# A change to a kernel

A Trainium2 kernel in raw Bass. Each change is traced through the code before it is run; then its result is given, and at the end why.

## The inputs

From the reference program:

~~~python
D_MODEL = 1024
BATCH = 1
SEQ = 512
DEPTH = 2
DEC_BATCH = 8
DEC_SEQ = 4
PAST_LEN = 256
PAGE_SIZE = 128
N_A = DEPTH // 2
N_B = DEPTH - N_A
RWKV_HEAD = 64
RWKV_H = D_MODEL // RWKV_HEAD
LORA_DECAY = 64
LORA_A = 64
LORA_V = 32
LORA_G = 160
GN_EPS = 64e-5
N_HEADS = 16
HEAD_DIM = 64
N_KV = 4
GROUP = N_HEADS // N_KV
CMP_STRIDE = 16
CMP_LEN = 2 * CMP_STRIDE
CMP_HID = 2 * HEAD_DIM
SEL_BLOCK = 64
N_SEL = 16
WINDOW = 512
Q_BLOCK = 64
QROW_BUDGET = 256
D_FF = 2816
RMS_EPS = 1e-6
NEG_INF = -1e30
FORCED_SCORE = 1e4
kernel_name = 'yoco_rwkv7_nsa_macaron_step'
RWKV_PARAMS = ('rw_mu', 'rw_w_rkv', 'rw_w0', 'rw_w1', 'rw_w2', 'rw_a0', 'rw_a1', 'rw_a2',
               'rw_g1', 'rw_g2', 'rw_k_k', 'rw_k_a', 'rw_r_k', 'rw_lnx_w', 'rw_lnx_b', 'rw_w_o')
~~~

The reference program's inputs, by name, type and shape:

~~~text
x_prompt: float32 [1, 512, 1024]
x_sample: float32 [8, 4, 1024]
cache_cs: float32 [20, 128, 4, 4, 64]
cache_win: float32 [8, 256, 2, 4, 64]
state_shift: float32 [1, 8, 1024]
state_wkv: float32 [1, 8, 16, 64, 64]
page_table: int32 [8, 2]
norm_g: float32 [2, 3, 1024]
ffn_w_in: float32 [2, 2, 1024, 5632]
ffn_w_out: float32 [2, 2, 2816, 1024]
rw_mu: float32 [1, 6, 1024]
rw_w_rkv: float32 [1, 3, 1024, 1024]
rw_w0: float32 [1, 1024]
rw_w1: float32 [1, 1024, 64]
rw_w2: float32 [1, 64, 1024]
rw_a0: float32 [1, 1024]
rw_a1: float32 [1, 1024, 64]
rw_a2: float32 [1, 64, 1024]
rw_g1: float32 [1, 1024, 160]
rw_g2: float32 [1, 160, 1024]
rw_k_k: float32 [1, 1024]
rw_k_a: float32 [1, 1024]
rw_r_k: float32 [1, 16, 64]
rw_lnx_w: float32 [1, 1024]
rw_lnx_b: float32 [1, 1024]
rw_w_o: float32 [1, 1024, 1024]
rw_v0: float32 [0, 1024]
rw_v1: float32 [0, 1024, 32]
rw_v2: float32 [0, 32, 1024]
kv_norm_g: float32 [1024]
kv_w: float32 [1024, 1536]
cmp_pos: float32 [2, 32, 64]
cmp_w1: float32 [2, 2048, 128]
cmp_w2: float32 [2, 128, 64]
b_w_in: float32 [1, 1024, 1072]
b_w_o: float32 [1, 1024, 1024]
final_g: float32 [1024]
~~~

## The kernel

This version passes the check below. Parts that the changes do not touch are left out, as marked.

~~~python
import math
from contextlib import ExitStack
import numpy as np
import concourse.bass as bass
from concourse import mybir
F32 = mybir.dt.float32
F32R = mybir.dt.float32r
I32 = mybir.dt.int32
ALU = mybir.AluOpType
ACT = mybir.ActivationFunctionType
AX = mybir.AxisListType.X
P = 128
D = 1024
DT = D // P
SEQ, DEC_B, DEC_T = 512, 8, 4
TOK = SEQ + DEC_B * DEC_T
# ... lines 17 to 19 left out
FTA = 12
FTB = FT - FTA
NH, HD, NKV = 16, 64, 4
PAST, PAGE = 256, 128
NPG = PAST // PAGE
CH = 64
NCMP = SEQ // 16
# ... lines 27 to 31 left out
SLOT = DT * TOK
# ... lines 33 to 37 left out
HH = 3 * SLOT
HL = HH + FTA * TOK
# ... lines 40 to 57 left out
VTOK = KEYS + 4 * TOK
ATAB = VTOK + 2560
KSLC_C, VSLC_C, VWIN_C = XH, XH + 4096, XR
QT = XR + SLOT
ATT = QT + SLOT
SBUF, PTB0 = ATT, ATT + 3168
# ... lines 64 to 82 left out
C_ID, C_ONE, C_BLK, C_HSEL, C_RESET = 0, 128, 256, 384, 512
# ... lines 84 to 93 left out
T_D0, T_DC, T_DH, T_DD = 0, 512, 640, 640 + 1280
T_PT2 = T_DD + 1024
LEVELS_P, LEVELS_D = (2, 4, 8, 16, 32), (2,)
def head_of(i, par):
    return (2 * (i // 4) + par) * 4 + i % 4
SLOPES = [float(np.exp2(np.float32(-8.0 * (h + 1) / NH))) for h in range(NH)]
def constants():
# ... lines 101 to 108 left out
    c[:, C_HSEL:C_HSEL + DT * NH] = hs.reshape(P, -1)
# ... lines 110 to 117 left out
    for n, m in enumerate(mp):
# ... lines 119 to 123 left out
    for n, m in enumerate(md):
# ... lines 125 to 127 left out
    expand = np.zeros((NH, DT, P), np.float32)
    for h in range(NH):
# ... lines 130 to 132 left out
    att = np.zeros((P, T_PT2), np.float32)
    att[:, T_D0:T_D0 + SEQ] = np.where(d0 <= 0, d0, NEG)
    dc = (16 * np.arange(NCMP)[None, None, :] + 31) - (P * np.arange(4)[None, :, None] + p[:, :, None])
    att[:, T_DC:T_DC + P] = np.where(dc <= 0, dc, NEG).reshape(P, P)
    j, h, tt = np.arange(P) // 64, (np.arange(P) % 64) // DEC_T, np.arange(P) % DEC_T
    slope = np.array(SLOPES, np.float32)[h][:, None]
# ... lines 139 to 150 left out
    att[:, T_DD:T_DD + 768] = dd.reshape(P, 768)
    att[:, T_DD + 768:T_DD + 1024] = (np.arange(PAST)[None, :] - pos) * slope
    valid = (np.arange(P) >= 31).astype(np.float32)[:, None]
    return c, expand.reshape(NH, D), att, valid
class Steps:
    def __init__(self, engine, sem):
        self.engine, self.sem, self.n = engine, sem, 0
# ... lines 158 to 161 left out
    def wait(self, n=None):
        self.engine.wait_ge(self.sem, self.n if n is None else n)
def program(nc, I, O):
    with ExitStack() as ctx:
# ... lines 166 to 170 left out
        arena = sb("arena", [P, ARENA])
# ... lines 172 to 177 left out
        hh, hl = split_at("hh", HH, FTA, TOK), split_at("hl", HL, FTA, TOK)
# ... lines 179 to 186 left out
        pst = ctx.enter_context(nc.psum_tensor("banks", [P, 8, 512], F32))
        def ar(off, *shape, p0=0, p1=P):
            n = 1
            for x in shape:
                n *= x
            v = arena[p0:p1, off:off + n]
            if len(shape) == 2:
                v = v.rearrange("p (a b) -> p a b", a=shape[0])
            elif len(shape) == 3:
                v = v.rearrange("p (a b c) -> p a b c", a=shape[0], b=shape[1])
            elif len(shape) == 4:
                v = v.rearrange("p (a b c d) -> p a b c d", a=shape[0], b=shape[1], c=shape[2])
            return v
        hT, xn = ar(H0, DT, TOK), ar(XN, DT, TOK)
        xr = ar(XR, DT, TOK)
        ident = const[:, C_ID:C_ID + P]
        ones = const[:, C_ONE:C_ONE + P]
        blk = const[:, C_BLK:C_BLK + P]
        hsel = const[:, C_HSEL:C_HSEL + DT * NH].rearrange("p (f h) -> p f h", f=DT)
# ... lines 206 to 218 left out
        w_w2, w_a2 = ar(LORA + 2304, D, p1=64), ar(LORA + 3328, D, p1=64)
        gs = ar(GS, 2, TOK)
        shift0 = ar(SHIFT0, DT, DEC_B)
        w_g2a, w_g2b = ar(G2, D), ar(G2 + 1024, D, p1=32)
        expand = ar(G2 + 1024, D, p0=32, p1=48)
        bc = ar(BC, TOK, p0=32, p1=48)
# ... lines 225 to 229 left out
        um = ar(CHB + 7 * 1024, 2, 2, 512, p1=32)
# ... lines 231 to 237 left out
        cpos = ar(CSM + 1280, 2, 32, p1=64)
        cw2 = ar(CSM + 1344, 2, HD)
        cred = ar(CSM + 1472, 2, P, p1=64)
        ctmp = ar(CSM + 1728, 32, P, p1=64)
        kcmp = ar(TAIL, 2, 160)
        vcmp_p, vcmp_d = ar(TAIL + 320, 256, p1=32), ar(TAIL + 576, 256)
        v_slc, v_win, v_new = ar(VTOK, 4, 256), ar(VTOK + 1024, 4, 256), ar(VTOK + 2048, 2, 256, p1=32)
# ... lines 245 to 256 stand in the diff
        multiplied = [sem("slot0_multiplied"), sem("slot1_multiplied")]
        taken = [sem("set0_taken"), sem("set1_taken")]
        w_hi = [sem("slot0_high"), sem("slot1_high")]
        w_split = [sem("slot0_split"), sem("slot1_split")]
        gate_done = [sem("gate0_done"), sem("gate1_done")]
# ... lines 262 to 289 left out
        table_in, caches_in, vwin_in, att_in = sem("table_in"), sem("caches_in"), sem("vwin_in"), sem("att_in")
        vt_mm, vt_ev = sem("vt_mm"), sem("vt_ev")
        gate_w_in, gate_mm, gate_sig, gate_tr, gates_done, gates_d_out, gates_d_in = (
            sem("gate_w_in"), sem("gate_mm"), sem("gate_sig"), sem("gate_tr"), sem("gates_done"),
            sem("gates_d_out"), sem("gates_d_in"))
        bias_ready, gates_s = sem("bias_ready"), sem("gates_s")
        score_mm, score_taken, negmax, exp_done, p_ready = (
            sem("score_mm"), sem("score_taken"), sem("negmax"), sem("exp_done"), sem("p_ready"))
        turned, turn_taken, o_mm, o_taken = sem("turned"), sem("turn_taken"), sem("o_mm"), sem("o_taken")
# ... lines 299 to 304 left out
        def _(sp):
            def stream(name, src):
                k0, n, _ = STAGES[name]
                with sp.Fori(0, n) as i:
                    for s in range(2):
                        sp.wait_ge(multiplied[s], i + k0)
                        sp.dma_start(raw[:, s, :], src[bass.ds(2 * i + s, 1)].rearrange("o p c -> p (o c)"))\
                            .then_inc(landed[s], 16)
            def stream_split(name, src, c0=0):
                k0, n, ks = STAGES[name]
                cols = cols_of(name)
                with sp.Fori(0, n) as i:
                    for s in range(2):
                        sp.wait_ge(w_split[s], i + ks)
                        sp.dma_start(raw[:, s, 0:cols],
                                     src[bass.ds(2 * i + s, 1)].rearrange("o p c -> p (o c)")[:, c0:c0 + cols])\
# ... lines 321 to 353 left out
        def _(pe):
# ... lines 355 to 367 left out
            def times(bank, s, tile, ah, al, start, stop):
                w = slice(tile * P, (tile + 1) * P)
                for wt, a, first, last in ((wh, ah, start, False), (wh, al, False, False), (wl, ah, False, stop)):
                    for half in range(2):
                        ins = mm(pst[:, bank + half, 0:HALF], wt[:, s, w], a[:, half * HALF:(half + 1) * HALF],
# ... lines 373 to 528 left out
            for u in range(5):
# ... lines 530 to 555 left out
                if u < 4:
                    for q in range(2):
                        t0 = u * P + 64 * q
                        turns = 2 * u + q
                        pe.wait_ge(st_ready, turns + 1)
# ... lines 561 to 568 left out
                        pe.wait_ge(pe_order, turns + 1)
# ... lines 570 to 608 left out
                else:
# ... lines 610 to 626 left out
                    for ft in range(DT):
                        last = pe.transpose(buf[0:32, ft * P:(ft + 1) * P], y0[:, ft, 0, :], ident)
# ... lines 629 to 631 left out
                    for h in range(NH):
# ... lines 633 to 638 left out
                    for h in range(NH):
# ... lines 640 to 716 left out
            for n, (src, tl) in enumerate([(8, t) for t in range(4)] + [(10, t) for t in range(4)]
# ... lines 718 to 722 left out
                for p in range(2):
                    last = pe.transpose(pst[0:m, b, p * P:(p + 1) * P], kvT[:, src + p, tl * P:tl * P + m],
                                        ident)
# ... lines 726 to 741 left out
            for tl in range(5):
                m = P if tl < 4 else 32
                last = pe.transpose(pst[0:m, 2, tl * 48:tl * 48 + 48], gT[:, tl * P:tl * P + m],
                                    ident[0:48, 0:48])
# ... lines 746 to 748 left out
            def scores(e):
                i, p, qt = e // 8, e // 4 % 2, e % 4
                f = slice(64 * p, 64 * p + 64)
                nk = P * (qt + 1)
                q = qT[f, i, qt * P:(qt + 1) * P]
                if e >= 2:
                    pe.wait_ge(score_taken, 3 * (e - 1))
                mm(pst[:, 2 * (e % 2), 0:nk], q, kslc[f, i // 4, 0:nk], start=True, stop=True)
                mm(pst[:, 2 * (e % 2) + 1, 0:nk], q, kwin[f, i // 4, 0:nk], start=True, stop=True)
# ... lines 758 to 784 stand in the diff
                    mm(out, v_slc[:, x, c], pt[:, x, :], start=(x == 0), stop=False)
                for x in range(qt + 1):
# ... lines 787 to 799 stand in the diff
            pe.wait_ge(o_taken, 16)
            for u in range(4):
                ee = E + u
                pe.wait_ge(score_taken, 3 * E + 2 * u)
                for j in range(2):
                    b = 2 * u + j
                    r = slice(64 * j, 64 * j + 64)
                    for out, src in ((pst[r, 0, 0:128], lambda x: kcmp[:, x, 32:160]),
# ... lines 808 to 810 left out
                                      lambda x: kslc_c[:, 2 * b:2 * b + 2, x, :]),
                                     (pst[r, 1, 256:512], lambda x: kwin_c[:, b, x, :])):
                        for x in range(2):
                            last = mm(out, qbd[:, x, b, :], src(x), start=(x == 0), stop=(x == 1))
                last.then_inc(score_mm, 1)
# ... lines 816 to 823 stand in the diff
                    b = 2 * u + j
                    for x in range(2):
                        c, rows = slice(x * P, (x + 1) * P), slice(64 * j + 32 * x, 64 * j + 32 * x + 32)
                        o = (b * 2 + x) * 32
                        out = pst[:, 5, o:o + 32]
                        mm(out, vcmp_d[:, c], pt[:, 0, rows], start=True, stop=False)
                        for pg in range(NPG):
                            mm(out, vslc_c[:, 2 * b + pg, c], pt[:, 1 + pg, rows], start=False, stop=False)
                            mm(out, vwin_c[:, 2 * b + pg, c], pt[:, 3 + pg, rows], start=False, stop=False)
                        mm(out, v_new[:, 0, c], pt[0:32, 5, rows], start=False, stop=False)
                        last = mm(out, v_new[:, 1, c], pt[0:32, 6, rows], start=False, stop=True)
                last.then_inc(o_mm, 1)
            pe.wait_ge(o_taken, 20)
# ... lines 837 to 841 left out
        def _(act):
            def split(name, i, s):
# ... lines 844 to 847 left out
                act.activation(wh[:, s, 0:cols], raw[:, s, 0:cols], ACT.Copy).then_inc(w_hi[s], 1)
# ... lines 849 to 871 left out
            def norm(n, splits):
                act.wait_ge(sum_done, n + 1)
                act.activation(halves(sg[:, 0, :]), bank2(0), ACT.Sqrt, bias=eps[:], scale=1.0 / D)\
                   .then_inc(root_done, 1)
                if splits is not None:
                    for ft in range(DT):
                        act.wait_ge(xr_done, splits * DT + ft + 1)
                        act.activation(xh[:, ft, :], xr[:, ft, :], ACT.Copy).then_inc(xh_done, 1)
            def ffn(f, n, following=None):
                def hidden(name, before):
                    k0 = STAGES[name][0]
                    def finish(i, s):
# ... lines 884 to 887 left out
                        act.activation(hh[:, bass.ds(2 * i + s, 1), :].rearrange("p o c -> p (o c)"),
                                       sg[:, s, :], ACT.Copy).then_inc(hid_hi[s], 1)
# ... lines 890 to 918 left out
            for n, (fn, out) in enumerate(((ACT.Tanh, sg[0:64, 0, :]), (ACT.Copy, sg[0:64, 1, :]),
# ... lines 920 to 926 left out
            for ft in range(DT):
                e = ft % 2
                act.wait_ge(lw_mm, ft + 1)
                act.activation(halves(sigw[:, ft, :]), bank2(4 * e), ACT.Sigmoid, bias=par(Q_W0, ft))\
                   .then_inc(lw_sig, 1)
                act.activation(halves(a_t[:, ft, :]), bank2(4 * e + 2), ACT.Sigmoid, bias=par(Q_A0, ft))\
                   .then_inc(lw_sig, 1)
            k0, pairs, _ = STAGES["v"]
            for n in range(2 * pairs):
                s = n % 2
                act.wait_ge(multiplied[s], k0 + n // 2 + 1)
                for m in range(2):
                    ins = act.activation(halves(t_v[:, 2 * n + m, :]), bank2(4 * s + 2 * m), ACT.Copy)
                ins.then_inc(taken[s], 1)
            k0 = STAGES["rk"][0]
            for m in range(DT):
# ... lines 943 to 951 left out
                act.activation(halves(KR), bank2(2), ACT.Copy)
                act.activation(halves(RR), bank2(0), ACT.Copy).then_inc(taken[s], 1)
# ... lines 954 to 956 left out
            act.activation(halves(bc), pst[32:48, 6:8, 0:HALF], ACT.Copy).then_inc(bonus_done, 1)
# ... lines 958 to 960 left out
            for u in range(5):
                n = P if u < 4 else 32
                levels = LEVELS_P if u < 4 else LEVELS_D
                for b, dst in ((0, V_), (1, B_), (2, K_)):
                    act.activation(dst[0:n], flat(empty(b)[0:n]), ACT.Copy).then_inc(emptied[b], 1)
                skip(3, 0, 1, 2, 3)
                for x in range(len(levels)):
                    if u < 4:
                        act.activation(PP, flat(empty(0)), ACT.Copy).then_inc(emptied[0], 1)
                    else:
                        src = flat(empty(0)[0:32]).rearrange("p (a c) -> p a c", a=NH)[:, :, 0:32]
                        act.activation(PP[0:32].rearrange("p (a c) -> p a c", a=NH)[:, :, 0:32], src, ACT.Copy)\
                           .then_inc(emptied[0], 1)
                    skip(*((1, 2) if x < len(levels) - 1 else (2,)))
                if u < 4:
                    for q in range(2):
                        r = slice(64 * q, 64 * q + 64)
                        act.activation(PP[r], flat(empty(3)[r]), ACT.Copy).then_inc(emptied[3], 1)
                        act.activation(UU[r], flat(empty(0)[r]), ACT.Copy).then_inc(emptied[0], 1)
                        t0 = u * P + 64 * q
                        buf = empty(1)
                        for p in range(2):
                            f = slice(64 * p, 64 * p + 64)
                            ins = act.activation(t_r[f, :, t0:t0 + 64],
                                                 buf[f, p, :].rearrange("p (f t) -> p f t", f=DT), ACT.Copy)
                        ins.then_inc(emptied[1], 1)
                        skip(2)
                else:
                    act.activation(PP[0:32], flat(empty(3)[0:32]), ACT.Copy).then_inc(emptied[3], 1)
                    buf = empty(1)
                    for p in range(2):
                        f = slice(64 * p, 64 * p + 64)
                        ins = act.activation(y0[f].rearrange("p f x t -> p (f x t)"), buf[f, p, :], ACT.Copy)
                    ins.then_inc(emptied[1], 1)
                    skip(0)
                    act.activation(UU[0:32], flat(empty(2)[0:32]), ACT.Copy).then_inc(emptied[2], 1)
# ... lines 997 to 1013 left out
            for n in range(2 * pairs):
                s = n % 2
                act.wait_ge(multiplied[s], k0 + n // 2 + 1)
                for m in range(2):
                    ins = act.activation(halves(kvT[:, 2 * n + m, :]), bank2(4 * s + 2 * m), ACT.Copy)
# ... lines 1019 to 1021 left out
            act.activation(cmpT[:, :, :, 0:SEQ].rearrange("p a b c -> p (a b) c"), kvT[:, 4:8, 0:SEQ], ACT.Copy)\
               .then_inc(kv_done, 1)
            act.wait_ge(cmp_mm, 1)
            act.activation(cbias[:, 0:2], pst[:, 4, 0:2], ACT.Copy).then_inc(cmp_ev, 1)
            act.wait_ge(cmp_ev, 1)
            act.wait_ge(chid_zero, 1)
            for kv in range(2):
                act.wait_ge(cmp_mm, 2 + kv)
                for p in range(2):
                    act.activation(chid[:, 2 * kv + p, :, 0:NBLK],
                                   pst[:, 2 * kv + p, 0:2 * NBLK].rearrange("p (x n) -> p x n", x=2),
                                   ACT.Gelu_apprx_tanh, bias=cbias[:, kv:kv + 1]).then_inc(cmp_ev, 1)
            act.wait_ge(cmp_mm, 4)
            act.activation(kcmp, pst[:, 5, 0:320].rearrange("p (x n) -> p x n", x=2), ACT.Copy).then_inc(cmp_ev, 1)
            act.activation(vcmp_p, pst[0:32, 6, 0:256], ACT.Copy).then_inc(cmp_ev, 1)
            act.activation(vcmp_d, pst[:, 7, 0:256], ACT.Copy).then_inc(cmp_ev, 1)
            act.wait_ge(cmp_mm, 4)
            for n in range(10):
                act.wait_ge(vt_mm, n + 1)
                b = n % 4
                if n < 8:
                    dst, m = (v_slc, v_win)[n // 4][:, n % 4, :], P
                else:
                    dst, m = v_new[:, n - 8, :], 32
                act.activation(dst, pst[0:m, b, 0:256], ACT.Copy).then_inc(vt_ev, 1)
# ... lines 1047 to 1055 left out
            for n in range(2 * pairs):
# ... lines 1057 to 1059 left out
                act.wait_ge(multiplied[s], k0 + n // 2 + 1)
                for m in range(2):
                    ins = act.activation(halves(qT[:, 2 * n + m, :]), bank2(4 * s + 2 * m), ACT.Copy,
                                         scale=HD ** -0.5)
                ins.then_inc(taken[s], 1)
            act.wait_ge(gate_mm, 1)
# ... lines 1066 to 1079 stand in the diff
                    ins = act.activation(s[:, c], s[:, c], ACT.Exp, bias=sm[:, x, 4 + n:5 + n],
                                         accum_out=sm[:, x, 8 + n:9 + n])
                ins.then_inc(exp_done, 1)
            def copies(e):
# ... lines 1084 to 1097 stand in the diff
                act.wait_ge(negmax, e + 1)
                for n, c in enumerate((slice(0, 128), slice(128, 416), slice(416, 704))):
                    ins = act.activation(s[:, c], s[:, c], ACT.Exp, bias=sm[:, x, 4 + n:5 + n],
                                         accum_out=sm[:, x, 8 + n:9 + n])
# ... lines 1102 to 1113 stand in the diff
            act.wait_ge(o_taken, 20)
            for ft in range(DT):
                act.activation(xh[:, ft, :], oT[:, ft, :], ACT.Copy).then_inc(oh_done, 1)
            pipeline("bo", squares("bo", 6, 2), "inA3")
            norm(6, 4)
            ffn(3, 7)
            norm(7, None)
        @block.vector
        def _(dve):
# ... lines 1123 to 1150 left out
            def norm(n, q, splits=None, last=False):
# ... lines 1152 to 1158 left out
                dst = xn if splits is None else xr
                for ft in range(DT):
                    ins = dve.scalar_tensor_tensor(out=dst[:, ft, :], in0=hT[:, ft, :], scalar=par(q, ft),
                                                   in1=sg[:, 1, :], op0=ALU.mult, op1=ALU.mult)
# ... lines 1163 to 1172 left out
            def ffn(f, n, following=None):
                def hidden(name, before):
                    def finish(i, s):
                        dve.wait_ge(gate_done[s], i + (before + 1))
                        dve.tensor_tensor(halves(sg[:, s, :]), halves(sg[:, s, :]), bank2(4 * s + 2), ALU.mult)\
# ... lines 1178 to 1180 left out
                        dve.tensor_tensor(hl[:, t, :].rearrange("p o c -> p (o c)"), sg[:, s, :],
                                          hh[:, t, :].rearrange("p o c -> p (o c)").bitcast(F32), ALU.subtract)\
# ... lines 1183 to 1189 left out
            def add(name, tiles, factor, n=None):
                k0 = STAGES[name][0]
                def finish(i, s):
                    dve.wait_ge(multiplied[s], i + (k0 + 1))
                    for m in range(tiles):
                        dst = hT[:, bass.ds((2 * i + s) * tiles + m, 1), :]\
                            .rearrange("p o (h c) -> p (o h) c", h=2)
                        ins = dve.scalar_tensor_tensor(out=dst, in0=bank2(4 * s + 2 * m), scalar=factor,
                                                       in1=dst, op0=ALU.mult, op1=ALU.add)
# ... lines 1199 to 1214 left out
            do(dve.tensor_scalar(const[:, C_PAR + 21 * 8:C_PAR + 22 * 8],
                                 const[:, C_PAR + Q_KA * 8:C_PAR + Q_KA * 8 + 8], -1.0, 1.0, ALU.mult, ALU.add))
# ... lines 1217 to 1227 left out
            do(dve.tensor_scalar(xx[:, :, 0:1], xn[:, :, 0:1], -1.0, None, ALU.mult))
# ... lines 1229 to 1233 left out
            for c, dst in ((3, xs_w), (4, xs_a), (5, xs_g), (0, xs_r), (1, xs_k), (2, xs_v)):
                for ft in range(DT):
                    ins = dve.scalar_tensor_tensor(out=dst[:, ft, :], in0=xx[:, ft, :], scalar=par(Q_MU + c, ft),
                                                   in1=xn[:, ft, :], op0=ALU.mult, op1=ALU.add)
                ins.then_inc(xs_done, 1)
            for ft in range(DT):
# ... lines 1240 to 1242 left out
                dve.tensor_tensor_scan(cumw[:, ft, :], reset, sigw[:, ft, :], 0.0, ALU.mult, ALU.add)\
                   .then_inc(cum_done, 1)
            dve.wait_ge(lora_act, 4)
            for m in range(DT):
# ... lines 1247 to 1258 left out
                dve.tensor_tensor(SQ, KK_, KK_, ALU.mult).then_inc(kksq_done, 1)
# ... lines 1260 to 1276 left out
                dve.scalar_tensor_tensor(out=SQ, in0=RR, scalar=par(Q_RK, m), in1=KP,
                                         op0=ALU.mult, op1=ALU.mult).then_inc(rk_done, 1)
                own.wait()
                do(dve.tensor_tensor(t_b[:, m, :], KR, EN, ALU.mult))
                dve.tensor_tensor(t_k[:, m, :], KP, EN, ALU.mult).then_inc(temps_free, 1)
# ... lines 1282 to 1289 left out
            for u in range(5):
# ... lines 1291 to 1294 left out
                eye = const[0:n, C_I:C_I + c].unsqueeze(1).to_broadcast([n, NH, c])
                skip(0, 1, 2)
                def masked(dst, b, x, n=n, c=c):
                    return dve.tensor_tensor(by_head(dst[0:n], c), by_head(flat(empty(b)[0:n]), c), mask(x), ALU.mult)
# ... lines 1299 to 1301 left out
                do(dve.tensor_tensor(by_head(XT[0:n], c), by_head(ABT[0:n], c), mask(M_UP), ALU.mult))
# ... lines 1303 to 1322 left out
                if u < 4:
                    for q in range(2):
# ... lines 1325 to 1330 left out
                        dve.tensor_tensor(st[:], st[:], w, ALU.mult).then_inc(st_ready, 1)
                        st_ready_n[0] += 1
                else:
# ... lines 1334 to 1344 left out
                    for p in range(2):
                        f = slice(64 * p, 64 * p + 64)
                        src = buf[f, p, :].rearrange("p (f t) -> p f t", f=DT)[:, :, 0:32]
                        ins = dve.tensor_tensor(t_r[f, :, SEQ:TOK], src, y0[f, :, 1, :], ALU.add)
                    ins.then_inc(emptied[1], 1)
                    for ft in range(DT):
# ... lines 1351 to 1355 left out
                        dve.tensor_tensor(s0T[:, ft], s0T[:, ft], w, ALU.mult).then_inc(wkv_ready, 1)
            first_seen = list(seen)
            for ft in range(DT):
                buf = empty(ft % 4)[:, :, 0:HALF]
                dve.scalar_tensor_tensor(out=halves(t_r[:, ft, :]), in0=buf, scalar=-1.0 / HD,
                                         in1=halves(t_r[:, ft, :]), op0=ALU.mult, op1=ALU.add)\
                   .then_inc(emptied[ft % 4], 1)
            for ft in range(DT):
                buf = empty(ft % 4)[:, :, 0:HALF]
                dve.tensor_scalar(halves(t_k[:, ft, :]), buf, 1.0 / HD, GN_EPS, ALU.mult, ALU.add)\
                   .then_inc(emptied[ft % 4], 1)
            for ft in range(DT):
# ... lines 1368 to 1371 left out
                do(dve.tensor_tensor(t_r[:, ft, :], t_r[:, ft, :], t_k[:, ft, :], ALU.mult))
                own.wait()
                do(dve.tensor_scalar(t_r[:, ft, :], t_r[:, ft, :], par(Q_LNW, ft), par(Q_LNB, ft),
                                     ALU.mult, ALU.add))
            for ft in range(DT):
                buf = empty(ft % 4)[:, :, 0:HALF]
                do(dve.tensor_tensor(halves(t_a[:, ft, :]), halves(t_v[:, ft, :]), buf, ALU.mult))
# ... lines 1379 to 1381 left out
            for ft in range(DT):
                buf = empty(ft % 4)[:, :, 0:HALF]
                dve.wait_ge(emptied[ft % 4], first_seen[ft % 4] + 5 + ft // 4)
                dve.tensor_tensor(halves(t_r[:, ft, :]), halves(t_r[:, ft, :]), buf, ALU.mult)\
# ... lines 1386 to 1413 left out
            dve.tensor_copy(gS, pst[0:32, 2, 192:240]).then_inc(gates_s, 1)
# ... lines 1415 to 1417 left out
            dve.wait_ge(att_in, 16)
            dve.tensor_scalar(g0, g0, cbias[:, 2:3], None, ALU.mult).then_inc(gates_done, 1)
# ... lines 1420 to 1423 left out
            for x in range(2):
                for p in range(2):
                    f = slice(64 * p, 64 * p + 64)
                    src = qT[f, 4 * x:4 * x + 4, SEQ:TOK].rearrange("p g (b t) -> p g b t", t=DEC_T)
                    dst = qbd[f, x].rearrange("p b (x k g t) -> p x k g b t", x=2, k=2, g=4)[:, x, p]
                    for g in range(4):
                        ins = dve.tensor_copy(dst[:, g], src[:, g])
# ... lines 1431 to 1453 stand in the diff
                do(dve.reciprocal(sm[:, x, 12:15], sm[:, x, 8:11]))
                own.wait()
                do(dve.tensor_tensor(sm[:, x, 8:11], sm[:, x, 12:15],
                                     g_p[:, qt, 3 * h:3 * h + 3], ALU.mult))
                own.wait()
                for n, c in ((1, slice(0, nk)), (2, slice(512, 512 + nk)), (0, slice(1024, 1024 + NCMP))):
                    ins = dve.tensor_scalar(s[:, c], s[:, c], sm[:, x, 8 + n:9 + n], None, ALU.mult)
                ins.then_inc(p_ready, 1)
            def take_out(hh):
                i, p = hh // 2, hh % 2
# ... lines 1464 to 1476 stand in the diff
                e = E + u
                s, x = sbuf[u % 2], u % 2
                dve.wait_ge(score_mm, e + 1)
                if u == 0:
                    dve.wait_ge(turned, 3 * E)
                if u >= 2:
                    dve.wait_ge(turned, 3 * E + 2 * (u - 1))
                dve.wait_ge(p_ready, e)
                dd = att[:, T_DD + 192 * u:T_DD + 192 * u + 192]
                dc = att[:, T_DD + 768:T_DD + 1024]
                do(dve.tensor_tensor(s[:, 0:128], pst[:, 0, 0:128], dd[:, 0:128], ALU.add))
                do(dve.tensor_tensor(s[:, 384:416], pst[:, 0, 128:160], dd[:, 128:160], ALU.add))
                dve.tensor_tensor(s[:, 672:704], pst[:, 0, 160:192], dd[:, 160:192], ALU.add)\
                   .then_inc(score_taken, 1)
                do(dve.tensor_tensor(s[:, 128:384], pst[:, 1, 0:256], dc, ALU.add))
                dve.tensor_tensor(s[:, 416:672], pst[:, 1, 256:512], dc, ALU.add).then_inc(score_taken, 1)
                own.wait()
                dve.wait_ge(score_taken, 3 * E + 2 * u + 2)
                for n, c in enumerate((slice(0, 128), slice(128, 416), slice(416, 704))):
                    do(dve.tensor_reduce(sm[:, x, n:n + 1], s[:, c], AX, ALU.max))
                own.wait()
                dve.tensor_scalar(sm[:, x, 4:7], sm[:, x, 0:3], -1.0, None, ALU.mult).then_inc(negmax, 1)
# ... lines 1499 to 1501 left out
                do(dve.tensor_tensor(sm[:, x, 8:11], sm[:, x, 12:15], g_d[:, u, :], ALU.mult))
                own.wait()
                for n, c in enumerate((slice(0, 128), slice(128, 416), slice(416, 704))):
                    ins = dve.tensor_scalar(s[:, c], s[:, c], sm[:, x, 8 + n:9 + n], None, ALU.mult)
                ins.then_inc(p_ready, 1)
            dve.wait_ge(o_mm, E + 4)
            for x in range(2):
                for p in range(2):
                    f = slice(64 * p, 64 * p + 64)
                    src = pst[f, 5, :].rearrange("p (b x k g t) -> p x k g b t", b=DEC_B, x=2, k=2, g=4)[:, x, p]
                    dst = oT[f, 4 * x:4 * x + 4, SEQ:TOK].rearrange("p g (b t) -> p g b t", t=DEC_T)
                    for g in range(4):
                        ins = dve.tensor_copy(dst[:, g], src[:, g])
                    ins.then_inc(o_taken, 1)
# ... lines 1516 to 1526 left out
        def _(pool):
# ... lines 1528 to 1530 left out
            for dst, src in ((w_w1, "w1"), (w_a1, "a1"), (w_g1, "g1"), (w_w2, "w2"), (w_a2, "a2"),
                             (shift0, "shift0")):
                pool.dma_start(dst, I[src]).then_inc(lora_in, 16)
# ... lines 1534 to 1537 left out
            pool.dma_start(cbias[:, 2:3], I["valid"]).then_inc(att_in, 16)
# ... lines 1539 to 1543 left out
            for u in range(5):
# ... lines 1545 to 1548 left out
                for x in range(len(levels)):
# ... lines 1550 to 1553 left out
                    m = const[0:n, o:o + c].unsqueeze(1).to_broadcast([n, NH, c])
                    al = AL[0:n].rearrange("p (a c) -> p a c", a=NH)[:, :, 0:c]
                    ab = ABT[0:n].rearrange("p (a c) -> p a c", a=NH)[:, :, 0:c]
                    pool.tensor_tensor(al, ab, m, ALU.mult).then_inc(al_ready, 1)
# ... lines 1558 to 1560 left out
            for ft in range(DT):
# ... lines 1562 to 1564 left out
                for p in range(2):
                    h, o = 2 * ft + p, p * 512 + ft * 64
                    seq = const[0:32, C_SEQ:C_SEQ + DEC_B].unsqueeze(2).to_broadcast([32, DEC_B, HD])
                    for n, src in enumerate((UU[0:32, o:o + 64], V_[0:32, h * 64:h * 64 + 64])):
                        dst = um[:, p, n, :].rearrange("p (b i) -> p b i", b=DEC_B)
                        own.do(pool.tensor_tensor(dst, src.unsqueeze(1).to_broadcast([32, DEC_B, HD]), seq, ALU.mult))
# ... lines 1571 to 1586 left out
            with pool.Fori(0, DEC_B * NPG) as i:
                page = pool.value_load(ptab[0:1, bass.ds(i, 1)], min_val=0, max_val=I["pages"].shape[0] - 1)
                src = I["pages"][bass.ds(page, 1), :, 0:512].rearrange("o p (a t) -> p (o a) t", a=4)
                dst = cmpT.rearrange("p a b c -> p (a b) c")[:, :, bass.ds(SEQ + i * PAGE, PAGE)]
                pool.dma_start(dst, src).then_inc(cache_cmp_in, 16)
            pool.memset(chid[:, :, :, NBLK:NBLK + 1], 0.0).then_inc(chid_zero, 1)
            pool.wait_ge(cw_in, 64)
            for kv in range(2):
                if kv:
                    pool.wait_ge(cred_done, kv)
                pool.tensor_tensor(ctmp, cw1[0:64, kv], cpos[:, kv, :].unsqueeze(2).to_broadcast([64, 32, P]),
                                   ALU.mult).then_inc(cprod, 1)
# ... lines 1599 to 1608 left out
                pool.dma_start(O["s_winv"][b, PAST - DEC_T:PAST, :], v_new[DEC_T * b:DEC_T * b + DEC_T, 1, :])\
                    .then_inc(win_out, 16)
            pool.dma_start(att, I["att"]).then_inc(att_in, 16)
            k = end_of("outB2")
            pool.wait_ge(multiplied[0], k)
            pool.wait_ge(multiplied[1], k)
# ... lines 1615 to 1620 stand in the diff
                page = pool.value_load(ptab[0:1, bass.ds(i, 1)], min_val=0, max_val=I["pages"].shape[0] - 1)
                pool.dma_start(kslc_c[:, bass.ds(i, 1)].rearrange("p o x t -> p (o x t)"),
                               I["pages"][bass.ds(page, 1), :, 512:768].rearrange("o p c -> p (o c)"))\
                    .then_inc(caches_in, 16)
                pool.dma_start(vslc_c[:, bass.ds(i, 1), :].rearrange("p o c -> p (o c)"),
                               I["pages"][bass.ds(page, 1), :, 768:1024].rearrange("o p c -> p (o c)"))\
                    .then_inc(caches_in, 16)
            pool.dma_start(vwin_c, I["win_v"].rearrange("b (g p) c -> p (b g) c", g=NPG)).then_inc(vwin_in, 16)
            pool.wait_ge(gates_s, 1)
            pool.dma_start(I["scratch"], gS).then_inc(gates_d_out, 16)
            pool.wait_ge(gates_d_out, 16)
            for b in range(DEC_B):
# ... lines 1633 to 1645 stand in the diff
    x = w.reshape(*lead, k // P, P, n // P // group, group, P)
    d = len(lead)
    x = x.transpose(*range(d), d + 2, d + 1, d + 3, d + 0, d + 4)
    return np.ascontiguousarray(x).reshape(*lead, n // P // group, P, group * k)
def by_feature(v):
# ... lines 1651 to 1653 left out
def kernel(**inputs):
# ... lines 1655 to 1658 left out
    head_order = [head_of(i, p) for i in range(DT) for p in range(2)]
    cols = np.concatenate([np.arange(h * HD, h * HD + HD) for h in head_order])
    const, expand, att, valid = constants()
# ... lines 1662 to 1676 left out
    arrays = {
# ... lines 1678 to 1690 left out
        "expand": expand, "att": att, "valid": valid,
# ... lines 1692 to 1697 left out
    in_map, I, O = {}, {}, {}
    for name, v in arrays.items():
        v = np.ascontiguousarray(v)
        in_map[f"in_{name}"] = v
        I[name] = nc.dram_tensor(f"in_{name}", v.shape, mybir.dt.from_np(v.dtype), kind="ExternalInput").ap()
    I["scratch"] = nc.dram_tensor("scratch", (DEC_B * DEC_T, 48), F32, kind="Internal").ap()
# ... lines 1704 to 1710 left out
    p_wkv = r["p_wkv"].reshape(2, HD, DT, HD).transpose(2, 0, 3, 1).reshape(1, 1, NH, HD, HD)
    s_wkv = r["s_wkv"].reshape(2, HD, DT, DEC_B, HD).transpose(3, 2, 0, 4, 1).reshape(1, DEC_B, NH, HD, HD)
# ... lines 1713 to 1720 left out
~~~

## The check

Each version is built for the chip and then run in the instruction-level simulator with its race detector on. The run must end, and the outputs must be finite and agree with the reference within bounds. A version can fail by a data race, a semaphore race, a deadlock, NaN or inf, wrong values, a read of memory that it has not written, or a refusal by the build. The simulator fills memory that was never written with NaN and refuses most reads of bytes that still belong to an earlier tile.

## Change 1, to the kernel above

~~~diff
--- before.py
+++ after.py
@@ -245,12 +245,12 @@
         kwin_c, kslc_c = ar(KWIN_C, DEC_B, 2, PAST), ar(KSLC_C, DEC_B * NPG, 2, PAGE)
         vslc_c, vwin_c = ar(VSLC_C, DEC_B * NPG, 256), ar(VWIN_C, DEC_B * NPG, 256)
         qT = oT = ar(QT, DT, TOK)
-        sbuf = [ar(SBUF, 1056), ar(SBUF + 1056, 1056)]
+        sbuf = [ar(SBUF + n * 1056, 1056) for n in range(3)]
         ptb = [ar(PTB0, 9, P), ar(PTB1, 9, P)]
         att = ar(ATAB, T_PT2)
         wgt = ar(ATT, DT, 48)
         gT = ar(ATT + 384, TOK, p1=48)
-        gS = ar(ATT + 384 + TOK, 48, p1=32)
+        gS = ar(ATAB + T_PT2, 48, p1=32)
         qbd = sg[:].rearrange("p a b -> p (a b)")[:, 0:1024]\
             .rearrange("p (x b r) -> p x b r", x=2, b=DEC_B)
         landed = [sem("slot0_landed"), sem("slot1_landed")]
@@ -758,27 +758,28 @@
                 if e >= 1:
                     pe.wait_ge(score_taken, 3 * e - 2)
                 mm(pst[:, 4, 0:NCMP], q, kcmp[f, i // 4, 0:NCMP], start=True, stop=True).then_inc(score_mm, 1)
-            def turn_group(blocks, n):
-                if n >= 2:
-                    pe.wait_ge(turn_taken, n - 1)
+            def turn_group(blocks, bank, c0, free):
+                if free > 0:
+                    pe.wait_ge(turn_taken, free)
                 for x, (src, m) in enumerate(blocks):
-                    last = pe.transpose(pst[0:m, 6 + n % 2, x * P:(x + 1) * P], src, ident)
+                    last = pe.transpose(pst[0:m, bank, c0 + x * P:c0 + (x + 1) * P], src, ident)
                 last.then_inc(turned, 1)
             def turn_probs(e):
                 qt = e % 4
-                s = sbuf[e % 2]
+                s = sbuf[e % 3]
                 pe.wait_ge(p_ready, e + 1)
-                turn_group([(s[:, x * P:(x + 1) * P], P) for x in range(qt + 1)], 3 * e)
-                turn_group([(s[:, 512 + x * P:512 + (x + 1) * P], P) for x in range(qt + 1)], 3 * e + 1)
-                turn_group([(s[:, 1024:1024 + NCMP], NCMP)], 3 * e + 2)
+                turn_group([(s[:, x * P:(x + 1) * P], P) for x in range(qt + 1)], 6, 0, 3 * e)
+                turn_group([(s[:, 512 + x * P:512 + (x + 1) * P], P) for x in range(qt + 1)], 7, 0, 3 * e - 1)
+            def turn_cmp(e):
+                turn_group([(sbuf[e % 3][:, 1024:1024 + NCMP], NCMP)], 6, 0, 3 * e + 1)
             def values(e):
                 i, p, qt = e // 8, e // 4 % 2, e % 4
                 f = slice(64 * p, 64 * p + 64)
                 kvh = 2 * (i // 4) + p
                 pt = ptb[e % 2]
                 pe.wait_ge(turn_taken, 3 * e + 3)
-                if qt == 0 and e >= 4:
-                    pe.wait_ge(o_taken, e // 4)
+                if qt == 0 and e >= 8:
+                    pe.wait_ge(o_taken, e // 4 - 1)
                 out = pst[f, 5, qt * P:(qt + 1) * P]
                 c = slice(kvh * 64, kvh * 64 + 64)
                 for x in range(qt + 1):
@@ -787,13 +788,15 @@
                     mm(out, v_win[:, x, c], pt[:, 4 + x, :], start=False, stop=False)
                 mm(out, vcmp_p[:, c], pt[0:NCMP, 8, :], start=False, stop=True).then_inc(o_mm, 1)
             E = 2 * DT * 4
-            for e in range(E + 2):
+            for e in range(E + 3):
+                if 2 <= e <= E + 1:
+                    turn_probs(e - 2)
                 if e < E:
                     scores(e)
-                if 1 <= e <= E:
-                    turn_probs(e - 1)
-                if e >= 2:
-                    values(e - 2)
+                if 2 <= e <= E + 1:
+                    turn_cmp(e - 2)
+                if e >= 3:
+                    values(e - 3)
             pe.wait_ge(qbd_done, 4)
             pe.wait_ge(caches_in, 16 * (2 * DEC_B * NPG + 1))
             pe.wait_ge(vwin_in, 16)
@@ -816,8 +819,8 @@
                 pe.wait_ge(p_ready, ee + 1)
                 s = sbuf[u % 2]
                 turn_group([(s[:, x * P:(x + 1) * P], P) for x in range(3)]
-                           + [(s[:, 416:544], P)], 3 * E + 2 * u)
-                turn_group([(s[:, 544:672], P), (s[:, 384:416], 32), (s[:, 672:704], 32)], 3 * E + 2 * u + 1)
+                           + [(s[:, 416:544], P)], 6, 0, 3 * E + 2 * u - 1)
+                turn_group([(s[:, 544:672], P), (s[:, 384:416], 32), (s[:, 672:704], 32)], 7, 0, 3 * E + 2 * u)
                 pe.wait_ge(turn_taken, 3 * E + 2 * u + 2)
                 pt = ptb[u % 2]
                 for j in range(2):
@@ -1066,14 +1069,13 @@
             act.activation(halves(gT), pst[0:48, 0:2, 0:HALF], ACT.Sigmoid).then_inc(gate_sig, 1)
             E = 2 * DT * 4
             turns = [0]
-            def copy_turned(dst, m, n):
+            def copy_turned(dst, m, n, b, c0=0):
                 act.wait_ge(turned, turns[0] + 1)
-                b = 6 + turns[0] % 2
                 turns[0] += 1
-                act.activation(dst, pst[0:m, b, 0:n * P].rearrange("p (x c) -> p x c", x=n), ACT.Copy)\
+                act.activation(dst, pst[0:m, b, c0:c0 + n * P].rearrange("p (x c) -> p x c", x=n), ACT.Copy)\
                    .then_inc(turn_taken, 1)
             def exps(e):
-                qt, s, x = e % 4, sbuf[e % 2], e % 2
+                qt, s, x = e % 4, sbuf[e % 3], e % 2
                 nk = P * (qt + 1)
                 act.wait_ge(negmax, e + 1)
                 for n, c in enumerate((slice(1024, 1024 + NCMP), slice(0, nk), slice(512, 512 + nk))):
@@ -1084,14 +1086,14 @@
                 qt, pt = e % 4, ptb[e % 2]
                 if e >= 2:
                     act.wait_ge(o_mm, e - 1)
-                copy_turned(pt[:, 0:qt + 1, :], P, qt + 1)
-                copy_turned(pt[:, 4:4 + qt + 1, :], P, qt + 1)
-                copy_turned(pt[0:NCMP, 8:9, :], NCMP, 1)
-            for e in range(E + 1):
-                if e < E:
-                    exps(e)
-                if e >= 1:
-                    copies(e - 1)
+                copy_turned(pt[:, 0:qt + 1, :], P, qt + 1, 6)
+                copy_turned(pt[:, 4:4 + qt + 1, :], P, qt + 1, 7)
+                copy_turned(pt[0:NCMP, 8:9, :], NCMP, 1, 6)
+            for e in range(1, E + 2):
+                if e <= E:
+                    exps(e - 1)
+                if e >= 2:
+                    copies(e - 2)
             for u in range(4):
                 e = E + u
                 s, x = sbuf[u % 2], u % 2
@@ -1102,12 +1104,11 @@
                 ins.then_inc(exp_done, 1)
                 pt = ptb[u % 2]
                 act.wait_ge(o_mm, E if u < 2 else E + u - 1)
-                copy_turned(pt[:, 0:4, :], P, 4)
+                copy_turned(pt[:, 0:4, :], P, 4, 6)
                 act.wait_ge(turned, turns[0] + 1)
-                b = 6 + turns[0] % 2
                 turns[0] += 1
-                act.activation(pt[:, 4, :], pst[:, b, 0:P], ACT.Copy)
-                act.activation(pt[0:32, 5:7, :], pst[0:32, b, P:3 * P].rearrange("p (x c) -> p x c", x=2),
+                act.activation(pt[:, 4, :], pst[:, 7, 0:P], ACT.Copy)
+                act.activation(pt[0:32, 5:7, :], pst[0:32, 7, P:3 * P].rearrange("p (x c) -> p x c", x=2),
                                ACT.Copy).then_inc(turn_taken, 1)
             act.wait_ge(o_mm, E + 4)
             split("bo", 0, 0)
@@ -1431,23 +1432,23 @@
                     ins.then_inc(qbd_done, 1)
             E = 2 * DT * 4
             def bias_max(e):
-                hh, qt, s, x = e // 4, e % 4, sbuf[e % 2], e % 2
+                hh, qt, s, x = e // 4, e % 4, sbuf[e % 3], e % 2
                 nk = P * (qt + 1)
                 if qt == 0:
                     dve.wait_ge(bias_ready, hh + 1)
                 dh = ar(ATAB + T_DH + 640 * (hh % 2), 640)
                 dve.wait_ge(score_mm, e + 1)
-                if e >= 2:
-                    dve.wait_ge(turned, 3 * (e - 1))
-                for n, (c, bank, w, t) in enumerate((
-                        (1024, 4, NCMP, 512 + qt * NCMP), (0, 2 * (e % 2), nk, (3 - qt) * P),
-                        (512, 2 * (e % 2) + 1, nk, (3 - qt) * P))):
-                    dve.tensor_tensor_reduce(s[:, c:c + w], pst[:, bank, 0:w], dh[:, t:t + w], 1.0, -3e38,
+                if e >= 3:
+                    dve.wait_ge(turned, 3 * (e - 2))
+                for n, (c, bank, c0, w, t) in enumerate((
+                        (1024, 4, 0, NCMP, 512 + qt * NCMP), (0, 2 * (e % 2), 0, nk, (3 - qt) * P),
+                        (512, 2 * (e % 2) + 1, 0, nk, (3 - qt) * P))):
+                    dve.tensor_tensor_reduce(s[:, c:c + w], pst[:, bank, c0:c0 + w], dh[:, t:t + w], 1.0, -3e38,
                                              ALU.add, ALU.max, sm[:, x, n:n + 1]).then_inc(score_taken, 1)
                 dve.wait_ge(score_taken, 3 * e + 3)
                 dve.tensor_scalar(sm[:, x, 4:7], sm[:, x, 0:3], -1.0, None, ALU.mult).then_inc(negmax, 1)
             def scale(e):
-                hh, qt, s, x = e // 4, e % 4, sbuf[e % 2], e % 2
+                hh, qt, s, x = e // 4, e % 4, sbuf[e % 3], e % 2
                 nk = P * (qt + 1)
                 h = head_of(hh // 2, hh % 2)
                 dve.wait_ge(exp_done, e + 1)
@@ -1464,13 +1465,13 @@
                 f = slice(64 * p, 64 * p + 64)
                 dve.wait_ge(o_mm, 4 * hh + 4)
                 dve.tensor_copy(oT[f, i, 0:SEQ], pst[f, 5, :]).then_inc(o_taken, 1)
-            for e in range(E + 3):
+            for e in range(E + 1):
                 if e < E:
                     bias_max(e)
-                if 1 <= e <= E:
+                if e >= 1:
                     scale(e - 1)
-                if e >= 5 and (e - 5) % 4 == 0 and (e - 5) // 4 < NH - 1:
-                    take_out((e - 5) // 4)
+                if e >= 7 and (e - 7) % 4 == 0:
+                    take_out((e - 7) // 4)
             take_out(NH - 1)
             dve.wait_ge(gates_d_in, 16 * DEC_B)
             for u in range(4):
@@ -1615,6 +1616,15 @@
             pool.dma_start(wgt, I["w_gate"]).then_inc(gate_w_in, 16)
             pool.wait_ge(xn_split, DT * 4)
             pool.memset(sg[:].rearrange("p a b -> p (a b)")[:, 0:1024], 0.0).then_inc(qbd_zero, 1)
+            pool.wait_ge(att_in, 32)
+            def bias(hh):
+                if hh >= 2:
+                    pool.wait_ge(score_taken, 12 * (hh - 1))
+                dst = ar(ATAB + T_DH + 640 * (hh % 2), 640)
+                pool.tensor_scalar(dst, att[:, 0:640], SLOPES[head_of(hh // 2, hh % 2)], None, ALU.mult)\
+                    .then_inc(bias_ready, 1)
+            bias(0)
+            bias(1)
             pool.wait_ge(gate_mm, 1)
             pool.dma_start(kwin_c, I["win_k"].rearrange("b p x t -> p b x t")).then_inc(caches_in, 16)
             with pool.Fori(0, DEC_B * NPG) as i:
@@ -1633,13 +1643,8 @@
                 pool.dma_start(g_d[64 * (b % 2):64 * (b % 2) + 64, b // 2, :],
                                I["scratch"].rearrange("(b t) (h c) -> b h t c", c=3, t=DEC_T)[b])\
                     .then_inc(gates_d_in, 16)
-            pool.wait_ge(att_in, 32)
-            for hh in range(NH):
-                if hh >= 2:
-                    pool.wait_ge(score_taken, 12 * (hh - 1))
-                dst = ar(ATAB + T_DH + 640 * (hh % 2), 640)
-                pool.tensor_scalar(dst, att[:, 0:640], SLOPES[head_of(hh // 2, hh % 2)], None, ALU.mult)\
-                    .then_inc(bias_ready, 1)
+            for hh in range(2, NH):
+                bias(hh)
 def tiles_of(w, group):
     k, n = w.shape[-2:]
     lead = w.shape[:-2]
~~~

### Trace

1. Hunks, in diff order.
- `sbuf` goes from two to three slots of 1056 columns; `gS` moves from `ATT + 384 + TOK` to `ATAB + T_PT2`.
- PE: `turn_group` takes bank, column and free count. The compressed turn becomes `turn_cmp` (bank 6). The `o_taken` wait is one head looser. The loop is one step deeper.
- PE decode: groups in banks 6 and 7 with explicit counts.
- ACT: `copy_turned` takes a bank; `exps` uses `sbuf[e % 3]`; the loop is shifted; decode reads bank 7.
- DVE: `sbuf[e % 3]`, the wait `turned >= 3 * (e - 2)`, and `take_out` at e = 7, 11, ...
- Pool: `bias(0)` and `bias(1)` move ahead of the cache loads; the others stay last.

2. Space for the third slot. `SBUF, PTB0 = ATT, ATT + 3168`, and 3 * 1056 = 3168, so slot 2 occupies ATT+2112..3168 and ends exactly where `ptb[0]` begins. `ptb[0]` is 9*128 = 1152 columns, ending at 4320, inside a slot of 8*544 = 4352. It fits.

3. Slot reuse. `bias_max(3)` writes `sbuf[0]` after `turned >= 3`, which covers groups 0, 1 and 2 of e=0. `bias_max(63)` waits for 183, the last group of e=60, also slot 0. `exps` and `scale` of the old block precede its turns through `exp_done` and `p_ready`. The indices match on PE, ACT and DVE.

4. Could `sm`, still two slots, be overrun by the deeper pipeline? DVE runs `bias_max(e)` and then `scale(e-1)`, so `scale(e-2)`, which waited for `exp_done >= e-1`, is issued before `bias_max(e)` touches the same `x`. The DVE order of these calls is the same as before; the depth was added on PE.

5. Banks 6 and 7. Group numbers are 3e (bank 6), 3e+1 (bank 7) and 3e+2 (bank 6), and ACT consumes in that order.
- Group 3e needs group 3e-1 taken: count 3e, passed as `3 * e`.
- Group 3e+1 needs group 3e-2: count 3e-1, as passed; at e=0 this is -1 and there is no earlier group.
- Group 3e+2 needs group 3e: count 3e+1, as passed.
All are exact.

6. Decode turns. With u=0, bank 6 was last used by group 3E-1 and needs count 3E, yet only `3 * E - 1` is passed. Is that short? `values(E-1)` earlier on PE waited for `turn_taken >= 3*63+3 = 192 = 3E`, which closes it. With u=1, bank 6 needs group 3E taken, count 3E+1; passed 3E+1. Bank 7 needs group 3E+1 taken, count 3E+2; passed 3E+2. DVE at u=0 waits `turned >= 192`, so slots 0 and 1 are both free of prefill.

7. First trips, for deadlock. PE issues scores(0), scores(1), then turn_probs(0). That needs `p_ready` 1: DVE e=1 runs bias_max(1), then scale(0), whose `exp_done` 1 comes from ACT exps(0). PE runs scores(2) on `score_taken >= 3` and `>= 4`, both met. turn_cmp(0) needs `turn_taken` 1: ACT passes exps(1) on `negmax` 2, already available, then copies group 0. At PE e=3, turn_probs(1) needs `p_ready` 2 from DVE e=2, which needs only scores(2). turn_cmp(1) needs `turn_taken` 4, from copies(1) after exps(2), with `negmax` 3 given. values(0) needs 3.

8. Middle trip. DVE e=7 runs bias_max(7) (scores(7), `turned` 15), scale(6), then `take_out(0)`, which needs `o_mm` 4, from values(3) at PE e=6. PE reaches that with `p_ready` 5, and with copies(4), which needs `o_mm` 3 from values(2) at PE e=5. No cycle. values(8) at PE e=11 needs `o_taken` 1, given at DVE e=7.

9. Last trips. `take_out` runs at e=7..63 for heads 0..14, plus the explicit head 15, making 16. ACT's range(1, 66) gives exps 0..63 and copies 0..63. values(63) runs at PE e=66, inside E+3 iterations. values(60) waits for `o_taken` 14, from `take_out(13)` at DVE e=59. PE then waits for 16, which is reached.

10. Bank 5 with the looser wait. values(4) may write while DVE reads head 0. Head parity p selects `f = slice(64 * p, 64 * p + 64)`, so PE writes partitions 64-127 while DVE reads 0-63. The Trainium skill's PSUM page states that different 32-partition quadrants of one bank may be accessed together, and that a starting matmul clears bits only in quadrants it writes. Head 2 reuses head 0's half and waits `o_taken >= 1`. No collision follows.

11. `ptb` stays at two slots: copies(e) waits for `o_mm >= e-1`, meaning values(e-2) is done. `oT` overlaps `qT`: `take_out(hh)` overwrites only the head's own half and tile, and `o_mm` 4hh+4 follows all four of its scores on PE.

12. The Pool move. `bias(0)` reads `att[:, 0:640]` and writes T_DH. The moved `att_in >= 32` wait covers both the `valid` and `att` loads, 16 each. `bias(2)` waits for `score_taken >= 12`, the end of head 0; heads 0 and 1 need no later Pool work, and the gate DMAs before it depend only on gates. No cycle.

13. What did the old placement protect? Formerly `bias_ready` came after `gates_d_out`, so `sbuf[0]` (ATT..1056) was written only after the DMA had read `gS` at ATT+928..976. That order is gone, so `gS` had to move. The new columns ATAB+2944..2992 start just past `att`, which ends at T_PT2 = 2944, so neither the att load nor bias touches them. Is anything else there, such as `ptb[1]`? `PTB1` and `ARENA` are defined in lines left out. If `ptb[1]` lay there, ACT's copies(1) would be unordered with the DMA; the printed lines do not show it. The remaining `wgt` and `gT` bytes are finished with on the gate chain: `gS` is taken from bank 2, where PE transposed `gT`, before DVE starts `bias_max(0)`. The DVE wait for that transpose is in left-out lines.

14. Weighing. No count or slot fails on the printed lines. The riskiest access is `gS` at its new place, whose neighbours are only partly visible; `att = ar(ATAB, T_PT2)` closes the visible side. The next is the early reuse of bank 5, closed by the disjoint `f` halves and `o_taken >= e // 4 - 1`. The forecast is a pass, with a data race at `gS` as the residual risk.

Verdict before the run: it passes the check (chance of passing: 77 in 100).

### Result

The version passed the check.

## Why change 1 passed

A near version failed with a data race:

~~~text
RaceCondition: Single-core race (core 0)
READ(arena) without proper synchronization with prior op WRITE(arena) which is DVE instruction #892, but this READ is only synchronized with DVE instructions through #820. The current op is SDMA packets on SWDGE queue 0 (qPoolDynamic) engines 0,1,2,3,4,5,6,7,8,9,10,11,12,13,14,15 (#86 on engine 0).
[cut]
~~~

From that version to this one:

~~~diff
--- before.py
+++ after.py
@@ -251,5 +251,5 @@
         wgt = ar(ATT, DT, 48)
         gT = ar(ATT + 384, TOK, p1=48)
-        gS = ar(ATT + 384 + TOK, 48, p1=32)
+        gS = ar(ATAB + T_PT2, 48, p1=32)
         qbd = sg[:].rearrange("p a b -> p (a b)")[:, 0:1024]\
             .rearrange("p (x b r) -> p x b r", x=2, b=DEC_B)
~~~

The place most easily broken is `gS`. `pool.dma_start(I["scratch"], gS)` waits only for `gates_s`, so DVE may run on while the DMA reads. At its old place `gS` takes columns ATT+928 to 976, inside `sbuf[0]` (ATT to ATT+1056).

In the kernel before the change two things protected it. `bias_ready` came after Pool's `gates_d_out` wait. Also, `sbuf[0]` held only even e, so qt 0 or 2, and the window scores stopped at column 896. With `e % 3`, e = 3 (qt 3) writes columns 512 to 1024 of slot 0, and the early `bias(0)` removes the ordering.

`gS = ar(ATAB + T_PT2, 48, p1=32)` puts the bytes at table offset 2944 to 2992, past `att` and outside every score slot.

The near version differs only in that line. Its message gives an SWDGE read of `arena` ordered with DVE through #820 but not with the write #892. Likely #820 is at or near the `gS` copy and #892 is a write of slot 0 at e = 3; the message names neither tensor. The rule, that a read must be ordered with every other engine's write to its bytes, is the checker's, shown by the message.

On a chip. No chip run of this version is shown, and a pass in the simulator leaves that open.

The trace in hindsight. The forecast was right. Step 13 decided it: the old `gS` lay in `sbuf[0]` and the early `bias_ready` removed the order. It missed that the two-slot layout never wrote columns 928 to 976, and that e = 3 is the first block to do so.

Step 7 is false in "needs only scores(2)": `p_ready` 2 also needs `exp_done` 2 from `exps(1)`, which is already free to run, so there is still no cycle.

Step 13 left `PTB1` and `ARENA` open because their lines are left out; the pass settles that no race or bounds fault was found there in the simulator. Its order of the `gT` transpose before `bias_max(0)` also rests on unseen lines.

To carry over. When score slots are added or rotated differently and a wait on the way to their first write moves earlier, list every small buffer that shares those columns, and check both which block first covers it and what orders its DMA read before that write.
